# A change to a kernel

A Trainium2 kernel in raw Bass. Each change is traced through the code before it is run; then its result is given, and at the end why.

## The inputs

From the reference program:

~~~python
D_MODEL = 1024
BATCH = 1
SEQ = 1024
DEPTH = 1
DEC_BATCH = 8
DEC_SEQ = 1
PAST_LEN = 2048
PAGE_SIZE = 128
HEAD_DIM = 64
NSA_HEADS = 8
NSA_GROUPS = 2
HPG = NSA_HEADS // NSA_GROUPS
ROT_DIM = HEAD_DIM // 4
ROPE_THETA = 500000.0
CMP_BLK = 32
CMP_STRIDE = 16
CMP_HID = HEAD_DIM
SLC_BLK = 64
N_SEL = 16
WINDOW = 512
Q_BLK = 128
HG_HEADS = 4
HG_FDIM = 128
HG_IDIM = 128
HG_CHUNK = 64
D_FF = 2816
CONV_W = 3
EPS = 1e-6
NEG = -1e30
NSA_WIDTH = NSA_HEADS * HEAD_DIM
KV_WIDTH = NSA_GROUPS * HEAD_DIM
HG_FWIDTH = HG_HEADS * HG_FDIM
HG_IWIDTH = HG_HEADS * HG_IDIM
IN_SPLITS = (NSA_WIDTH, KV_WIDTH, KV_WIDTH, KV_WIDTH, KV_WIDTH, KV_WIDTH, KV_WIDTH, 3 * NSA_HEADS,
             HG_FWIDTH, HG_FWIDTH, HG_IWIDTH, HG_IWIDTH, D_MODEL, D_MODEL)
N_IN = sum(IN_SPLITS)
kernel_name = 'nsa_hgrn2_gated_hybrid_step'
~~~

The reference program's inputs, by name, type and shape:

~~~text
x_prompt: float32 [1, 1024, 1024]
x_sample: float32 [8, 1, 1024]
cache_cmp_k: float32 [1, 160, 128, 2, 64]
cache_cmp_v: float32 [1, 160, 128, 2, 64]
cache_slc_k: float32 [1, 160, 128, 2, 64]
cache_slc_v: float32 [1, 160, 128, 2, 64]
cache_win_k: float32 [1, 8, 512, 2, 64]
cache_win_v: float32 [1, 8, 512, 2, 64]
state_hgrn: float32 [1, 8, 4, 128, 128]
state_ffn_conv: float32 [1, 8, 2, 2816]
page_table: int32 [8, 16]
c_prompt: float32 [1, 1024]
c_sample: float32 [8, 1024]
ada_w: float32 [1, 1024, 6144]
ada_b: float32 [1, 6144]
norm_attn: float32 [1, 1024]
norm_ffn: float32 [1, 1024]
w_in: float32 [1, 1024, 5400]
q_gain: float32 [1, 64]
k_gain: float32 [1, 3, 64]
cmp_w1: float32 [1, 2, 2048, 64]
cmp_w2: float32 [1, 2, 64, 64]
cmp_pe: float32 [1, 2, 32, 64]
hg_lb: float32 [2, 512]
hg_norm: float32 [1, 128]
w_br_nsa: float32 [1, 512, 1024]
w_br_hg: float32 [1, 512, 1024]
w_out: float32 [1, 1024, 1024]
w_up: float32 [1, 1024, 5632]
conv_w: float32 [1, 3, 2816]
conv_b: float32 [1, 2816]
w_down: float32 [1, 2816, 1024]
~~~

## The kernel

This version passes the check below. Parts that the changes do not touch are left out, as marked.

~~~python
import math
import numpy as np
import concourse.bass as bass
import concourse.mybir as mybir
F32 = mybir.dt.float32
F32R = mybir.dt.float32r
BF16 = mybir.dt.bfloat16
I32 = mybir.dt.int32
U32 = mybir.dt.uint32
U8 = mybir.dt.uint8
ALU = mybir.AluOpType
ACT = mybir.ActivationFunctionType
AX = mybir.AxisListType
P = 128
D = 1024
KT = D // P
SEQ = 1024
NB = 8
TOK = SEQ + NB
TT = SEQ // P
CH = TOK // 3
HD = 64
NH = 8
NG = 2
HPG = NH // NG
# ... lines 26 to 36 left out
NS_S = PAST // SLC + 1
# ... lines 38 to 40 left out
FT = DFF // P
# ... lines 42 to 52 left out
        self.kind, self.t, self.h, self.lo, self.n, self.last = kind, t, h, lo, n, last
# ... lines 54 to 63 left out
        self.before = self.base + self.n
# ... lines 65 to 71 left out
    add = np.zeros((P, 2, P), np.float32)
# ... lines 73 to 107 left out
def allocate(nc):
# ... lines 109 to 126 left out
    s.identb = sb("identb", [P, P], BF16)
    s.ones = sb("ones", [P, P], F32)
    s.add = sb("add", [P, 2, P], BF16)
# ... lines 130 to 139 left out
    s.psall = nc.alloc_psum_tensor("psall", [P, 8 * 512], F32)
    s.ps = [s.psall[:, 512 * i:512 * (i + 1)] for i in range(8)]
    s.stage_sems = []
    def sem(name):
        s.stage_sems.append(nc.alloc_semaphore(name))
# ... lines 145 to 160 left out
def wait(eng, sem, value):
    if not isinstance(value, int) or value > 0:
        eng.wait_ge(sem, value)
# ... lines 164 to 176 left out
def bc(ap, shape):
    return ap.to_broadcast(list(shape))
# ... lines 179 to 186 left out
class Norm:
    def __init__(self, s, name, A, shift, t, lo, sq, logs, rstd, part, banks):
        self.s, self.A, self.shift, self.t, self.lo = s, A, shift, t, lo
        self.sq, self.logs, self.rstd, self.part, self.banks = sq, logs, rstd, part, banks
        self.squared, self.summed, self.rstd_ready = (s.sem(f"{name}_{x}") for x in ("squared", "summed", "rstd"))
        self.scaled, self.hi_ready, self.ready = (s.sem(f"{name}_{x}") for x in ("scaled", "hi", "ready"))
    def square(self, act, k):
        wait(act, self.summed, k - 1)
        act.activation(self.sq[k % 2], self.s.xT[:, k, :], ACT.Square).then_inc(self.squared, 1)
    def sum(self, pe, k):
        pe.wait_ge(self.squared, k + 1)
        for c in range(3):
            last = pe.matmul(self.s.ps[self.banks[c]][:, 0:CH], self.s.ones[:, :], self.sq[k % 2][:, c * CH:(c + 1) * CH],
                             start=(k == 0), stop=(k == KT - 1))
        last.then_inc(self.summed, 1)
    def root(self, act):
        s = self.s
        act.wait_ge(self.summed, KT)
        for c in range(3):
            last = act.activation(self.logs[:, c * CH:(c + 1) * CH], s.ps[self.banks[c]][:, 0:CH], ACT.Ln,
                                  bias=s.eps[:, 0:1], scale=1.0 / D)
        s.act_chain.link(act, last)
        act.activation(self.rstd, self.logs, ACT.Exp, scale=-0.5).then_inc(self.rstd_ready, 1)
        act.wait_ge(self.rstd_ready, 1)
    def take_high(self, act):
        s = self.s
        for k in range(KT):
            act.wait_ge(self.scaled, k + 1)
            act.activation(s.hT[:, k, 0:SEQ], self.t[:, k, 0:SEQ], ACT.Identity,
                           bias=s.mod[:, self.shift + k, 0:1]).then_inc(self.hi_ready, 1)
# ... lines 217 to 235 left out
def stage_modulation(nc, s, T, norm, projections):
# ... lines 237 to 251 left out
    with nc.Block() as block:
        @block.sync
        def _(sp):
# ... lines 255 to 257 left out
            for n in range(PANELS):
                wait(sp, panel_used, n - 3)
# ... lines 260 to 390 left out
class Splits:
    def __init__(self, s):
# ... lines 393 to 401 left out
        self.v_copied, self.v_high, self.v_low = (s.sem(f"v_{n}") for n in ("copied", "high", "low"))
# ... lines 403 to 405 left out
    def lower_keys(self, v, kind, turn):
        v.wait_ge(self.k_round, 2 * turn + 1)
        v.tensor_tensor(self.kx[kind][0:HD, :], self.raw[kind][HD:P, 0:SEQ], self.kx[kind][HD:P, :],
                        ALU.subtract).then_inc(self.k_low_x, 1)
        v.wait_ge(self.k_round, 2 * turn + 2)
        v.wait_ge(self.k_low_x, turn + 1)
        v.tensor_tensor(self.ka[kind][HD:P, :], self.raw[kind][0:HD, 0:SEQ], self.rounded[kind][0:HD, :],
                        ALU.subtract).then_inc(self.k_low_a, 1)
    def place_keys(self, act, kind, turn):
        act.wait_ge(self.k_low_a, turn + 1)
        act.activation(self.ka[kind][0:HD, :], self.rounded[kind][0:HD, :], ACT.Copy).then_inc(self.k_high, 1)
    def packed(self, part):
        heads = self.source[part].rearrange("p c k (g d) -> p (c k) g d", g=NG)
# ... lines 419 to 421 left out
    def high_values(self, act, part):
        act.wait_ge(self.v_copied, 1)
        wait(act, self.v_low, part)
        heads, packed = self.packed(part)
        act.activation(packed[:, :, :, 1, :], heads, ACT.Copy).then_inc(self.v_high, 1)
    def low_values(self, pool, part):
        pool.wait_ge(self.v_high, part + 1)
        heads, packed = self.packed(part)
        pool.tensor_tensor(packed[:, :, :, 0, :], heads, packed[:, :, :, 1, :], ALU.subtract).then_inc(self.v_low, 1)
class CompressInputs:
# ... lines 432 to 453 left out
    def index(self, v):
        ch = self.s.dve_chain
        v.wait_ge(self.paged, 32)
        ch.link(v, v.tensor_copy(self.pages_f, self.pages.bitcast(I32)))
        ch.link(v, v.tensor_scalar(self.pages_f, self.pages_f, float(SUB_PER_PAGE), self.sub[:, 0:1], ALU.mult, ALU.add))
        v.tensor_copy(self.s.gidx[:, :], self.pages_f).then_inc(self.idx_ready, 1)
def stage_token_major(nc, s, T, weights, norm, splits, inputs):
# ... lines 461 to 477 left out
    with nc.Block() as block:
# ... lines 479 to 492 left out
        def _(sp):
# ... lines 494 to 523 left out
            sp.wait_ge(splits.v_low, 2)
# ... lines 525 to 529 left out
            for b in range(3):
                sp.wait_ge(sent[b], 16 * sum((3 if u < 2 * NT else u % NT >= TT - WIN // P)
                                             for u in range(NT, 3 * NT) if u % 3 == b))
        @block.tensor
        def _(pe):
            def turn(u):
# ... lines 536 to 578 left out
        def _(act):
# ... lines 580 to 593 left out
            for u in range(UNITS):
# ... lines 595 to 638 left out
                act.activation(st[0:n, 16:24], st[0:n, 8:16], ACT.Exp, scale=-0.5).then_inc(rstd_ready, 1)
        @block.vector
        def _(v):
# ... lines 642 to 648 left out
            for u in range(3 * NT):
# ... lines 650 to 655 left out
                if g == 0:
                    kinds, heads, gain, out = NG, HPG, 0, qn[u % 3]
                elif g == 1:
                    kinds, heads, gain, out = 2, NG, 1, qn[u % 3]
                else:
                    kinds, heads, gain, out = 1, NG, 3, qn[u % 3]
# ... lines 662 to 667 left out
                v.tensor_reduce(sums, parts(sqt), AX.X, ALU.add).then_inc(summed, 1)
# ... lines 669 to 680 left out
                for kd in range(kinds):
                    row = s.gain[0:n, gain + (kd if g else 0), :].unsqueeze(1)
# ... lines 683 to 700 left out
def stage_compress(nc, s, T, splits, inputs):
# ... lines 702 to 716 left out
    def pipeline(eng, first, second, third):
        first(0, 0, NSUB_P)
        first(0, 1, NSUB_P)
        second(0, 0, NSUB_P)
        first(1, 0, NSUB_S)
        second(0, 1, NSUB_P)
        third(0, 0, NSUB_P)
        first(1, 1, NSUB_S)
        second(1, 0, NSUB_S)
        third(0, 1, NSUB_P)
        with eng.Fori(2, NB + 1) as q:
            first(q, 0, NSUB_S)
            second(q - 1, 1, NSUB_S)
            third(q - 1, 0, NSUB_S)
            first(q, 1, NSUB_S)
# ... lines 732 to 738 left out
    with nc.Block() as block:
# ... lines 740 to 744 left out
        def _(pool):
# ... lines 746 to 748 left out
            for b in range(NB):
                for a, src in enumerate((T["cache_cmp_k"], T["cache_cmp_v"])):
# ... lines 751 to 756 left out
        def _(pe):
# ... lines 758 to 769 left out
            def turn(q, a, n):
                pe.wait_ge(*((prompt_in[a], 16) if isinstance(q, int) and q == 0 else (rows_in[a], 16 * q)))
                for bank in range(4):
                    wait(pe, evac_a if bank % 2 else evac_v, 2 * (2 * q + a - 1) + bank // 2 + 1)
                    for j in range(4):
                        last = pe.transpose(s.ps[bank][:, j * P:j * P + n], rows[a][0:n, 4 * bank + j, :],
                                            s.ident[0:n, 0:n])
                    last.then_inc(turned, 1)
            def mix(q, a, n):
                pe.wait_ge(evac_a, 2 * (2 * q + a) + 2)
                pe.wait_ge(evac_v, 2 * (2 * q + a) + 2)
                wait(pe, summed, 2 * q + a - 1)
                out = view(s.ps[4 + a], 0, NG, P)[:, :, 0:n]
# ... lines 783 to 785 left out
            def make(q, a, n):
                m = n - 1
                pe.wait_ge(gelu, 2 * q + a + 1)
                wait(pe, placed, 2 * q + a - 1)
                for g in range(NG):
# ... lines 791 to 797 left out
            pipeline(pe, turn, mix, make)
        def evacuate(eng, copy, done, banks):
            def run(q, a, n):
                wait(eng, mixed, 2 * q + a - 1)
                for bank in banks:
                    eng.wait_ge(turned, 4 * (2 * q + a) + bank + 1)
                    src = view(s.ps[bank], 0, 2, 2, P)
                    for s2 in range(2):
                        for g in range(NG):
                            last = copy(pairs[a][s2 * HD:(s2 + 1) * HD, g, 2 * bank:2 * bank + 2, 0:n],
# ... lines 808 to 811 left out
        def _(act):
            act.wait_ge(pe_terms, 1)
            def lift_gelu(q, a, n):
                m = n - 1
                act.wait_ge(mixed, 2 * q + a + 1)
                wait(act, summed, 2 * q + a - 1)
                src = view(s.ps[4 + a], 0, NG, P)
                act.activation(lifted[a][0:HD, :, 0:m], src[HD:P, :, 1:n], ACT.Identity,
                               bias=pe_h[0:HD, a:a + 1]).then_inc(lift, 1)
                act.wait_ge(summed, 2 * q + a + 1)
                wait(act, made, 2 * q + a - 1)
# ... lines 823 to 827 left out
        def _(v):
# ... lines 829 to 834 left out
            def add(q, a, n):
                m = n - 1
                v.wait_ge(lift, 2 * q + a + 1)
                wait(v, gelu, 2 * q + a - 1)
                src = view(s.ps[4 + a], 0, NG, P)
                v.tensor_tensor(hid[a][0:HD, :, 0:m], src[0:HD, :, 0:m], lifted[a][0:HD, :, 0:m],
                                ALU.add).then_inc(summed, 1)
            def place(q, a, n):
                m = n - 1
                v.wait_ge(made, 2 * q + a + 1)
                if a == 0:
                    keys = s.kcT.rearrange("p q n -> p (q n)")
                    for g in range(NG):
                        half = slice(g * HD, (g + 1) * HD)
                        last = v.tensor_copy(keys[half, bass.ds(q * P, m)], s.ps[6][half, g * P:g * P + m])
                else:
                    values = s.vc.rearrange("p q n -> p (q n)")
                    last = v.tensor_copy(values[0:m, bass.ds(q * P, P)], s.ps[7][0:m, 0:P])
                last.then_inc(placed, 1)
            pipeline(v, evacuate(v, v.tensor_copy, evac_v, (0, 2)), add, place)
def stage_prompt_attention(nc, s, T, splits):
    PROB = 6656
    prob = view(s.ring, 0, PROB)
    cmp_prob = view(s.ring, PROB, NH, HD)
    kx, ka, values, v_low, k_high = splits.kx, splits.ka, splits.values, splits.v_low, splits.k_high
    split_T = [[s.work_short(1024 * i + 512 * part, 512) for part in range(2)] for i in range(3)]
    cmp_mul = view(s.work, 3072, TT, HD)
    o_low = view(s.work, 3584, 512)
    HALF = TT // 2
    q_split = [[s.work_short(6176 + 1024 * i + 512 * part, HPG, P) for part in range(2)] for i in range(2)]
    cmp_add = view(s.work, 23880, 256).bitcast(BF16).rearrange("p (t n) -> p t n", t=TT)
    cmp_add_f = view(s.ring, 0, TT, HD)
    vc_short = s.work_short(24136, NG, 2, HD)
    top = view(s.work, 24392, 4)
    total = view(s.work, 24396, 4, HPG)
# ... lines 870 to 876 stand in the diff
    vc_high, vc_split = s.sem("a_vc_high"), s.sem("a_vc_split")
    q_high_p, q_high_a, q_low_p, q_low_v = (s.sem(f"a_{n}") for n in ("q_high_p", "q_high_a", "q_low_p", "q_low_v"))
    scored, maxed, exped, inverted, normed = (s.sem(f"a_{n}") for n in ("scored", "maxed", "exped", "inverted", "normed"))
    cmp_masked, cmp_inverted, cmp_normed = s.sem("a_cmp_masked"), s.sem("a_cmp_inverted"), s.sem("a_cmp_normed")
    turned, high_done, low_done, pv = s.sem("a_turned"), s.sem("a_high"), s.sem("a_low"), s.sem("a_pv")
# ... lines 882 to 892 stand in the diff
                keys = ([None] if kind == 2 else []) + list(range(u.lo, t + 1))
                for c in keys:
                    tiles.append((u, c))
                u.last = len(tiles) - 1
                size = HPG * u.n * P
                at = 0 if at + size > PROB else at
                u.at, u.end = at, at + size
                at += size
                u.freed = max([w.last + 1 for w in units if w.at < u.end and u.at < w.end], default=0)
                u.items = ([("cmp", u, 0)] if kind == 2 and g == 0 else []) + [("head", u, j) for j in range(HPG)]
                items += u.items
                units.append(u)
    number = {(kind, u.index, j): i for i, (kind, u, j) in enumerate(items)}
    pair_items = [max(number[x[0], x[1].index, x[2]] for u in units if u.pair == p for x in u.items) for p in range(2 * TT)]
# ... lines 907 to 933 stand in the diff
            sp.dma_start(cmp_add_f, T["c_cmp_add"]).then_inc(masks_in, 16)
            sp.dma_start(cmp_mul, T["c_cmp_mul"]).then_inc(masks_in, 16)
# ... lines 936 to 942 stand in the diff
                pool.tensor_copy(buf[0][half], s.qT[half, :, cols]).then_inc(q_high_p, 1)
# ... lines 944 to 956 stand in the diff
                column = (u.g * HPG + j) * 3 + u.kind
                pool.wait_ge(inverted, heads_before[i] + 1)
                p = probability(u, j)
                pool.tensor_scalar(p, p, recip[:, u.index % 4, j:j + 1], s.gates[:, u.t, column:column + 1],
                                   ALU.mult, ALU.mult).then_inc(normed, 1)
            queries(0)
            queries(1)
            for new, old in ((T["s_wk"], T["cache_win_k"]), (T["s_wv"], T["cache_win_v"])):
# ... lines 965 to 980 stand in the diff
            pool.wait_ge(window_out, 32)
        @block.tensor
# ... lines 983 to 990 stand in the diff
                                  bc(cmp_add[:, u.t, :].unsqueeze(1), (P, HPG, HD)), start=True, stop=False)
                    for h in range(HPG):
                        for g in range(NG):
                            last = pe.matmul(ps[:, 512 * g + h * HD:512 * g + h * HD + NC_P],
                                             s.qT[g * HD:(g + 1) * HD, h, cols],
                                             s.kcT[g * HD:(g + 1) * HD, 0, 0:NC_P], start=False, stop=(h == HPG - 1))
                    last.then_inc(scored, 1)
                    return
                pe.wait_ge(q_low_p, u.pair + 1)
                pe.wait_ge(q_low_v, u.pair + 1)
# ... lines 1001 to 1017 stand in the diff
                u, c = tiles[i]
                if i == u.first:
# ... lines 1020 to 1026 stand in the diff
                else:
                    for j in range(HPG):
                        last = pe.transpose(turn_ps[i % 2][:, j * P:(j + 1) * P],
                                            probability(u, j)[:, (c - u.lo) * P:(c - u.lo + 1) * P], s.ident[:, :])
                last.then_inc(turned, 1)
            def weigh(i):
                u, c = tiles[i]
                pe.wait_ge(low_done, i + 1)
                if i == pair_first[u.pair]:
                    wait(pe, o_done, u.pair - 1)
                rows = NC_P if c is None else P
                if c is None:
                    pe.wait_ge(vc_split, 1)
                    kept = vc_short[0:NC_P, u.g].rearrange("p x d -> p (x d)")
                else:
                    pe.wait_ge(v_low, c // HALF + 1)
                    kept = values[c // HALF][:, c % HALF, u.kind - 1, u.g].rearrange("p x d -> p (x d)")
                for part in range(2):
                    last = pe.matmul(out_ps[u.pair % 2], kept, split_T[i % 3][part][0:rows],
                                     start=(i == pair_first[u.pair] and part == 0),
                                     stop=(i == pair_last[u.pair] and part == 1))
# ... lines 1048 to 1066 stand in the diff
                act.activation(buf[0][other], s.qT[half, :, cols], ACT.Copy).then_inc(q_high_a, 1)
            def exponent(i):
                kind, u, j = items[i]
                act.wait_ge(maxed, i + 1)
                if kind == "cmp":
                    flat = cmp_prob.rearrange("p h n -> p (h n)")
                    act.activation(flat, flat, ACT.Exp).then_inc(exped, 1)
                    return
# ... lines 1075 to 1082 stand in the diff
                rows = NC_P if c is None else P
                act.wait_ge(turned, i + 1)
                wait(act, pv, i - 2)
                act.activation(split_T[i % 3][0][0:rows], turn_ps[i % 2][0:rows, :], ACT.Copy).then_inc(high_done, 1)
            def lower_half(p):
                act.wait_ge(pv, pair_last[p] + 1)
                wait(act, o_done, p)
                act.activation(o_low[0:HD], out_ps[p % 2][HD:P, :], ACT.Copy).then_inc(o_half, 1)
            queries(0)
            queries(1)
            act.activation(vc_short[0:NC_P, :, 1, :], s.vc[0:NC_P, 0, :].rearrange("p (g d) -> p g d", g=NG),
# ... lines 1094 to 1116 stand in the diff
        @block.vector
# ... lines 1118 to 1124 stand in the diff
                    v.wait_ge(scored, pair_items[p - 2] + 1)
                v.tensor_tensor(buf[1][other], s.qT[half, :, cols], buf[0][half], ALU.subtract).then_inc(q_low_v, 1)
            def maximum(i):
                kind, u, j = items[i]
# ... lines 1129 to 1142 stand in the diff
                                bc(most.unsqueeze(3), (P, NG, HPG, HD)), ALU.subtract).then_inc(maxed, 1)
            def invert(i):
                kind, u, j = items[i]
                if kind == "head":
                    v.wait_ge(exped, i + 1)
                    if u.index >= 4:
# ... lines 1149 to 1156 stand in the diff
                ch.link(v, v.reciprocal(cmp_total, cmp_total))
                v.tensor_tensor(cmp_total, cmp_total, gate, ALU.mult).then_inc(cmp_inverted, 1)
            def low_part(i):
                u, c = tiles[i]
                rows = NC_P if c is None else P
                v.wait_ge(high_done, i + 1)
# ... lines 1163 to 1169 stand in the diff
            queries(0)
            queries(1)
            v.wait_ge(masks_in, 32)
            v.tensor_copy(cmp_add, cmp_add_f).then_inc(mask_cast, 1)
# ... lines 1174 to 1198 stand in the diff
def stage_decode_attention(nc, s, T, next_weights):
    ROWS = NB * NH
    BUFS = 4
    buf = [view(s.ring, 2048 * i, 16, P) for i in range(BUFS)]
    of = [(b + 2) % BUFS for b in range(NB)]
    win_keys = [view(s.ring, 512 * b, 4, P) for b in range(NB)]
    win_vals = [view(s.work, 12384 + 512 * b, 4, P) for b in range(NB)]
    SLOTS = 3
    keys_hi = [s.work_short(8256 + 1024 * i, 512) for i in range(SLOTS)]
    keys_lo = [s.work_short(8768 + 1024 * i, 512) for i in range(SLOTS)]
    q_hi, q_lo = s.work_short(11328, NB * 72), s.work_short(24536, NB * 72)
    q_own = view(s.work, 25112, NB * 72)
    rows = view(s.work, X3, 2048)[0:ROWS]
# ... lines 1212 to 1221 left out
    grp = view(s.work, Y + 448, NB * NG)
# ... lines 1223 to 1235 left out
    o_rows = view(s.work, X3, NB, P)[0:NH]
    O = s.psall[0:NH, 0:2 * 512].rearrange("p (b c) -> p b c", c=P)
# ... lines 1238 to 1242 left out
    def source(i):
        return (win_keys[i], 0, s.ps[5]) if i < NB else (buf[of[i // 4 - 2]], 4 * (i % 4), s.ps[i % 4])
    def batch(i):
        return i if i < NB else i // 4 - 2
    with nc.Block() as block:
# ... lines 1248 to 1265 left out
        def _(pool):
            def gather(src, b):
                pool.indirect_dma_start(
                    out=buf[of[b]].rearrange("p t c -> p (t c)"), out_offset=None,
                    in_=src[0].rearrange("n (j t) g d -> (n j) (t g d)", t=CMP_STRIDE),
                    in_offset=bass.IndirectOffsetOnAxis(ap=s.gidx[:, b:b + 1], axis=0)).then_inc(buf_in[of[b]], 16)
            for b in range(NB):
                if b >= 2:
                    pool.wait_ge(turned, 4 * (b - 1))
                gather(T["cache_slc_k"], b)
            for b in range(NB):
# ... lines 1277 to 1280 left out
                gather(T["cache_slc_v"], b)
        @block.tensor
        def _(pe):
# ... lines 1284 to 1290 left out
            def turn(i):
                b = batch(i)
                src, first, _ = source(i)
# ... lines 1294 to 1297 left out
                wait(pe, lo_done, i - 1)
                for k in range(4):
                    last = pe.transpose(s.ps[6 + i % 2][:, k * P:(k + 1) * P], src[:, first + k, :], s.ident[:, :])
                last.then_inc(turned, 1)
            def score(i):
                b = batch(i)
                out = source(i)[2][0:ROWS, :]
                mine = slice(b * ROWS, (b + 1) * ROWS)
                pe.wait_ge(lo_done, i + 1)
                pe.matmul(out, q_hi[:, mine], keys_hi[i % SLOTS], start=(b == 0), stop=False)
                pe.matmul(out, q_hi[:, mine], keys_lo[i % SLOTS], start=False, stop=False)
                pe.matmul(out, q_lo[:, mine], keys_hi[i % SLOTS], start=False, stop=(b == NB - 1)).then_inc(scored, 1)
# ... lines 1310 to 1324 left out
            def to_keys(n, banks, small_at):
                for k in range(n):
                    last = pe.transpose(banks[k // 8][:, (k % 8) * ROWS:(k % 8 + 1) * ROWS],
# ... lines 1328 to 1335 left out
            for i in range(STEPS):
                turn(i)
                if i >= 2:
                    score(i - 2)
# ... lines 1340 to 1345 left out
            score(STEPS - 2)
            score(STEPS - 1)
            head = lambda w, b: w[:, b * NH:(b + 1) * NH]
# ... lines 1349 to 1351 left out
            for b in range(NB):
                pe.matmul(O[:, b, :], head(cmp_pT[0:NC_S], b), s.vc[0:NC_S, 1 + b, :], start=(b % 4 == 0), stop=False,
# ... lines 1354 to 1378 left out
        def _(act):
# ... lines 1380 to 1388 left out
            for i in range(STEPS):
                act.wait_ge(turned, i + 1)
                wait(act, scored, i - SLOTS + 1)
# ... lines 1392 to 1398 left out
        def _(v):
# ... lines 1400 to 1437 left out
            mine, other = bc(imp.unsqueeze(2), (ROWS, NS_S, NS_S)), bc(imp.unsqueeze(1), (ROWS, NS_S, NS_S))
# ... lines 1439 to 1452 left out
            def softmax_start(n, kind):
                new = st[:, 2 + kind:3 + kind]
# ... lines 1455 to 1458 left out
            def softmax_end(n, kind):
                new = st[:, 2 + kind:3 + kind]
# ... lines 1461 to 1480 left out
            after = {1: compressed_rows, 4: compressed_scale, 7: compressed_weights, 11: importance, 12: window_start,
# ... lines 1482 to 1537 left out
def stage_hgrn(nc, s, T, first_weights, next_weights):
# ... lines 1539 to 1543 left out
    X = [view(s.work, 21360, SEQ), view(s.work, 22384, SEQ), view(s.ring, 4096, SEQ)]
# ... lines 1545 to 1562 left out
    diff, exped, x_ready, dec_exped = s.sem("g_diff"), s.sem("g_exped"), s.sem("g_x_ready"), s.sem("g_dec_exped")
    level, picked = s.sem("g_level"), s.sem("g_picked")
# ... lines 1565 to 1583 left out
    with nc.Block() as block:
# ... lines 1585 to 1600 left out
        def _(pool):
            def load_states(h):
                wait(pool, states_out, 32 * h)
                wait(pool, dec_out, h)
# ... lines 1605 to 1609 left out
            def centre(h, u):
                bp = b[h % 2][:, 0:SEQ]
                pool.wait_ge(scanned, h + 1)
                if u in (0, 1, 2):
                    wait(pool, level, OUTS * (h - 1) + 5 + u)
# ... lines 1615 to 1629 left out
                else:
                    pool.wait_ge(oh_done, h + 1)
                    pairs = bp.rearrange("p (b m) -> p b m", m=2)
                    pool.tensor_tensor(X[2][:, 0:SEQ // 2], pairs[:, :, 1], pairs[:, :, 0], ALU.subtract).then_inc(diff, 1)
# ... lines 1634 to 1641 left out
            for n in range(LAST):
# ... lines 1643 to 1654 left out
                elif u == 3:
                    centre(h, 4)
                    pool.wait_ge(dec_in, 32 * (h + 1))
                    pool.tensor_tensor(vb, vb, bc(k[h % 2][:, SEQ:TOK].unsqueeze(2), (P, NB, P)), ALU.mult).then_inc(vb_ready, 1)
                elif u == 4:
                    centre(h, 5)
                    pool.wait_ge(dec_exped, h + 1)
                    pool.tensor_tensor(state, state, bc(dec_d.unsqueeze(2), (P, NB, P)), ALU.mult).then_inc(state_scaled, 1)
# ... lines 1663 to 1677 left out
        def _(pe):
            def project(n):
# ... lines 1680 to 1686 left out
                wait(pe, evac, n - 1)
# ... lines 1688 to 1692 left out
            def decay_level(h, u):
                o = OUTS * h + u
                pe.wait_ge(x_ready, LEVELS * h + u + 1)
                wait(pe, picked, o - 2)
# ... lines 1697 to 1705 left out
            def diagonal(h):
                for half in range(2):
                    o = OUTS * h + LEVELS + half
                    pe.wait_ge(picked, o - 2)
# ... lines 1710 to 1714 left out
            def attend(h, u):
                p = h % 2
                if u <= 6:
                    if u == 3:
                        pe.wait_ge(kd_ready, h + 1)
                        wait(pe, o_read, h)
# ... lines 1721 to 1733 left out
                if u == 7:
# ... lines 1735 to 1740 left out
                    pe.wait_ge(picked, OUTS * (h + 1))
# ... lines 1742 to 1765 left out
        def _(act):
            ch = s.act_chain
            def exponent(h, u):
                x = X[(0, 1, 2, 1, 0, 1, 2)[u]]
                act.wait_ge(diff, 8 * h + (0, 1, 2, 4, 5, 6, 7)[u] + 1)
                if u == 6:
                    act.activation(x[:, 0:SEQ // 2], x[:, 0:SEQ // 2], ACT.Exp).then_inc(exped, 1)
                    return
                m = 64 >> u
                act.activation(early(x, m), early(x, m), ACT.Exp, scale=-1.0)
                act.activation(late(x, m), late(x, m), ACT.Exp).then_inc(exped, 1)
            def evacuate(n):
# ... lines 1778 to 1780 left out
                if kind == 0:
                    if c == 0 and r >= 2:
                        act.wait_ge(diff, 8 * (r - 1))
                    act.activation(b[p][:, cols], src, ACT.Exp, scale=-1.0).then_inc(evac, 1)
# ... lines 1785 to 1789 left out
                else:
                    if c == 0 and r >= 1:
                        wait(act, o_read, r - 1)
                        wait(act, dec_done, r - 1)
# ... lines 1794 to 1796 left out
                    act.activation(k[1 - p][:, cols], src, ACT.Exp, scale=-1.0).then_inc(evac, 1)
                if c == 2 and kind != 1:
# ... lines 1799 to 1801 left out
                    act.activation(x, x, ACT.Exp, scale=-1.0).then_inc(done, 1)
            def attend(h, u):
                p = h % 2
                if u == 0:
                    act.wait_ge(scanned, h + 1)
                    wait(act, state_scaled, h)
                    act.activation(dec_d, b[p][:, SEQ:TOK], ACT.Exp).then_inc(dec_exped, 1)
                if u <= 2:
                    exponent(h, u)
                if u == 2:
                    act.wait_ge(diff, 8 * h + 4)
                    act.activation(X[0], X[0], ACT.Exp, scale=-1.0).then_inc(exped, 1)
                    exponent(h, 3)
                if u == 3:
                    act.wait_ge(level, OUTS * h + 3)
                    act.activation(X[2], b[p][:, 0:SEQ], ACT.Exp).then_inc(exped, 1)
# ... lines 1818 to 1822 left out
                if u == 8:
                    act.wait_ge(dec_sum, h + 1)
                    ch.link(act, act.activation(lnd, s.ps[5][:, NB:2 * NB], ACT.Ln, bias=s.eps[:, 0:1], scale=1.0 / P))
                    act.activation(rstd_d, lnd, ACT.Exp, scale=-0.5).then_inc(rstd_d_ready, 1)
            def square_output(h):
                act.wait_ge(o_ready, h + 1)
                wait(act, o_scaled, h)
# ... lines 1830 to 1834 left out
                act.activation(rstd, lnv, ACT.Exp, scale=-0.5).then_inc(rstd_ready, 1)
            act.preload_act_table_set(SAFE)
            act.wait_ge(lb_sub, 1)
            act.activation(st[:, 8:16], st[:, 8:16], ACT.Exp).then_inc(lb_exp, 1)
# ... lines 1839 to 1850 left out
        def _(v):
# ... lines 1852 to 1854 left out
            pair = st[:, 8:16].rearrange("p (a r) -> p a r", a=2)
# ... lines 1856 to 1861 left out
            v.tensor_tensor(pair, rows, bc(most.unsqueeze(1), (P, 2, 4)), ALU.subtract).then_inc(lb_sub, 1)
# ... lines 1863 to 1889 left out
            def pick(h, u):
                o = OUTS * h + u
                v.wait_ge(level, o + 1)
                wait(v, picked, o)
                m = 64 >> u
                dst = AT.rearrange("p c (b h m) -> p c b h m", h=2, m=m)[:, :, :, 1, :]
                mask = masks[:, u, :].rearrange("p (b m) -> p b m", m=m).unsqueeze(1)
                src = s.ps[2 + o % 3].rearrange("p (c b m) -> p c b m", c=TT, m=m)
                v.copy_predicated(dst, bc(mask, (P, TT, 64 // m, m)), src).then_inc(picked, 1)
            def pick_diagonal(h):
                for half in range(2):
                    o = OUTS * h + LEVELS + half
                    v.wait_ge(level, o + 1)
                    v.wait_ge(picked, OUTS * h + LEVELS)
                    mask = masks[:, 7:9, :].rearrange("p a n -> p (a n)").unsqueeze(1)
                    v.copy_predicated(AT[:, 4 * half:4 * half + 4, :], bc(mask, (P, 4, P)),
                                      view(s.ps[2 + o % 3], 0, 4, P)).then_inc(picked, 1)
            def weigh(h, u):
                p = h % 2
                x = X[(0, 1, 2, 1, 0, 1, 2)[u]]
                v.wait_ge(exped, 9 * h + (0, 1, 2, 4, 6, 7, 8)[u] + 1)
                if u == 6:
                    half = x[:, 0:SEQ // 2]
                    v.tensor_tensor(half, half, late(q[p][:, 0:SEQ], 1)[:, :, 0], ALU.mult).then_inc(x_ready, 1)
                    return
                m = 64 >> u
                v.tensor_tensor(early(x, m), early(x, m), early(k[p][:, 0:SEQ], m), ALU.mult)
                v.tensor_tensor(late(x, m), late(x, m), late(q[p][:, 0:SEQ], m), ALU.mult).then_inc(x_ready, 1)
            def attend(h, u):
# ... lines 1919 to 1923 left out
                if u == 3:
                    v.wait_ge(exped, 9 * h + 4)
                    v.tensor_tensor(X[0], X[0], k[p][:, 0:SEQ], ALU.mult).then_inc(kd_ready, 1)
# ... lines 1927 to 1932 left out
                if u == 4:
                    v.wait_ge(exped, 9 * h + 6)
                    v.tensor_copy(dec, chunks(X[2])[:, :, P - 1])
                    v.tensor_tensor(s.oH[:, h, 0:SEQ], q[p][:, 0:SEQ], X[2], ALU.mult).then_inc(oh_done, 1)
                if u == 6:
                    v.wait_ge(updates, h + 1)
                    wait(v, states_out, 32 * h)
# ... lines 1940 to 2123 left out
def stage_out_projection(nc, s, T, norm):
# ... lines 2125 to 2134 left out
    with nc.Block() as block:
# ... lines 2136 to 2153 left out
        def _(pe):
            for n in range(KT):
# ... lines 2156 to 2168 left out
                for c in range(3 if n else 0):
                    cols = slice(c * CH, (c + 1) * CH)
                    wait(pe, added, 3 * n + c - BANKS + 1)
# ... lines 2172 to 2229 left out
def stage_ffn(nc, s, T, up_weights, norm):
# ... lines 2231 to 2263 left out
    with nc.Block() as block:
# ... lines 2265 to 2365 left out
        def _(act):
# ... lines 2367 to 2370 left out
            def body(g, par, up, down):
                for h in range(2 if up else 0):
# ... lines 2373 to 2384 left out
                    tap, bias = conv[:, bass.ds(2 * FT + f, 1)], conv[:, bass.ds(3 * FT + f, 1)]
                    act.wait_ge(v_read, 3 * f + 1)
                    act.activation(y[:, 0:SEQ], u[:, 2:SEQ + 2], ACT.Identity, scale=tap, bias=bias)
                    act.activation(y[:, SEQ:TOK], tails[:, bass.ds(10 * f + 2, NB)], ACT.Identity, scale=tap,
                                   bias=bias).then_inc(conv_a, 1)
# ... lines 2390 to 2482 left out
def stage_output(nc, s, T):
# ... lines 2484 to 2486 left out
    with nc.Block() as block:
        @block.tensor
        def _(pe):
            for t in range(TT + 1):
                n = rows_of(t)
                for half in range(2):
                    g = 2 * t + half
                    wait(pe, done[half], t - 3)
# ... lines 2495 to 2498 left out
        def copy_half(eng, copy, half):
            for t in range(TT + 1):
                n = rows_of(t)
                eng.wait_ge(turned, 2 * t + half + 1)
                wait(eng, sent[t % 2], 16 * (t // 2))
# ... lines 2504 to 2574 left out
~~~

## The check

Each version is built for the chip and then run in the instruction-level simulator with its race detector on. The run must end, and the outputs must be finite and agree with the reference within bounds. A version can fail by a data race, a semaphore race, a deadlock, NaN or inf, wrong values, a read of memory that it has not written, or a refusal by the build. The simulator fills memory that was never written with NaN and refuses most reads of bytes that still belong to an earlier tile. The race detector takes semaphore waits and drains, with what follows from them, as order. Queue order serves between TensorE's matmuls and transposes, except in the row-tile case below; on another engine it does not order a compute instruction's write after an earlier compute instruction's read, whatever the distance. It also counts as data races, when nothing orders them, two engines on one PSUM bank and 32-partition quadrant, reads included; two matmuls from different row tiles of one tiling mode into one bank and quadrant; and two Pool instructions in which different Q7 cores both read or both write the same 16 partitions, the cores being counted from each operand's start partition. A wait on an engine's compute instruction covers its earlier compute instructions. Most reads of SBUF or PSUM bytes last written under another tensor's name are refused, padding included.

## Change 1, to the kernel above

~~~diff
--- before.py
+++ after.py
@@ -870,7 +870,6 @@
     recip = view(s.work, 24412, 4, HPG)
     cmp_top = view(s.work, 24428, NH)
     cmp_total = view(s.work, 24436, NH)
-    score = [s.psall[:, 1024 * i:1024 * (i + 1)] for i in range(2)]
     turn_ps = [s.ps[4], s.ps[5]]
     out_ps = [s.ps[6], s.ps[7]]
     masks_in, mask_cast, window_out = s.sem("a_masks"), s.sem("a_mask_cast"), s.sem("a_window_out")
@@ -882,11 +881,11 @@
     o_half, o_done, o_moved = s.sem("a_o_half"), s.sem("a_o_done"), [s.sem(f"a_o_moved_{e}") for e in "pav"]
     units, tiles, items = [], [], []
     at = 0
-    for t in range(TT):
+    for turn_t, t in enumerate(reversed(range(TT))):
         for g in range(NG):
             for kind in (1, 2):
                 u = Core()
-                u.t, u.g, u.kind, u.pair = t, g, kind, 2 * t + g
+                u.t, u.g, u.kind, u.pair, u.row = t, g, kind, 2 * turn_t + g, turn_t
                 u.lo = 0 if kind == 1 else max(0, t - WIN // P)
                 u.n = t + 1 - u.lo
                 u.index, u.first = len(units), len(tiles)
@@ -907,27 +906,44 @@
     pair_first = [min(u.first for u in units if u.pair == p) for p in range(2 * TT)]
     pair_last = [max(u.last for u in units if u.pair == p) for p in range(2 * TT)]
     heads_before = [sum(k == "head" for k, _, _ in items[:i]) for i in range(len(items) + 1)]
-    plan = []
-    AHEAD = 7
-    nxt, q_next = 0, 2
-    for i, (u, c) in enumerate(tiles):
-        if q_next < 2 * TT and pair_items[q_next - 2] < nxt:
-            plan.append(("queries", q_next))
-            q_next += 1
-        for k in range(2 * HPG):
-            if nxt == len(items):
-                break
-            new = items[nxt][1]
-            if not (new.index <= u.index or (k < 2 and new.first <= i + AHEAD and new.freed <= i)):
-                break
-            assert new.pair < q_next
-            plan.append(("score", nxt))
-            nxt += 1
-        plan.append(("tile", i))
-    def place(u):
-        return 512 - P * ((u.n + 1) // 2) if u.n > 4 else 0
+    SCORE_BANKS = 4
+    banks, freed_by = [], []
+    bank = 0
+    for i, (kind, u, j) in enumerate(items):
+        size = 1 if kind == "head" and u.n <= 4 else 2
+        bank = 0 if bank + size > SCORE_BANKS else bank
+        freed_by.append(max((w + 1 for w, (b, z) in enumerate(banks) if b < bank + size and bank < b + z), default=0))
+        banks.append((bank, size))
+        bank = (bank + size) % SCORE_BANKS
+    LOOK, SPACE, LEAST, SPARE = 4.0, 1.0, 0.5, 2.0
+    begins = []
+    for i, (kind, u, j) in enumerate(items):
+        later = len(u.items) - 1 - u.items.index(items[i])
+        p = max(u.first - LOOK - later * SPACE, begins[-1] + LEAST if begins else -LOOK * HPG, u.freed - SPARE)
+        begins.append(max(min(p, u.first - 0.1 + 0.0001 * i), u.freed - 0.9))
+    def of_items(name, after, before=None, picked=("cmp", "head")):
+        steps = []
+        for i, (kind, u, j) in enumerate(items):
+            if kind in picked:
+                p = begins[i] + after
+                steps.append((p if before is None else min(p, u.first + before + 0.0001 * i), name, i))
+        return steps
+    def of_tiles(name, after):
+        return [(i + after, name, i) for i in range(len(tiles))]
+    def of_pairs(name, after):
+        return [(pair_last[p] + after, name, p) for p in range(2 * TT)]
+    def of_queries(after):
+        return [(begins[pair_items[p - 2]] + after, "queries", p) for p in range(2, 2 * TT)]
+    def in_order(*steps):
+        return [(name, i) for _, name, i in sorted(sum(steps, []))]
+    def scores_of(i):
+        b, z = banks[i]
+        return s.psall[:, 512 * b:512 * (b + z)]
     def probability(u, j):
         return prob[:, u.at + j * u.n * P:u.at + (j + 1) * u.n * P]
+    def token_cols(p):
+        t = TT - 1 - p // 2
+        return slice(t * P, (t + 1) * P)
     with nc.Block() as block:
         @block.sync
         def _(sp):
@@ -936,7 +952,7 @@
         @block.gpsimd
         def _(pool):
             def queries(p):
-                g, cols, buf = p % 2, slice(p // 2 * P, (p // 2 + 1) * P), q_split[p % 2]
+                g, cols, buf = p % 2, token_cols(p), q_split[p % 2]
                 half = slice(g * HD, (g + 1) * HD)
                 if p >= 2:
                     pool.wait_ge(scored, pair_items[p - 2] + 1)
@@ -944,13 +960,15 @@
                 pool.wait_ge(q_high_p, p + 1)
                 pool.tensor_tensor(buf[1][half], s.qT[half, :, cols], buf[0][half], ALU.subtract).then_inc(q_low_p, 1)
                 pool.wait_ge(q_low_p, p + 1)
+            def mask(i):
+                u = items[i][1]
+                pool.wait_ge(exped, i + 1)
+                pool.tensor_tensor(cmp_prob, cmp_prob, bc(cmp_mul[:, u.t, :].unsqueeze(1), (P, NH, HD)),
+                                   ALU.mult).then_inc(cmp_masked, 1)
             def normalise(i):
                 kind, u, j = items[i]
                 if kind == "cmp":
-                    pool.wait_ge(exped, i + 1)
-                    pool.tensor_tensor(cmp_prob, cmp_prob, bc(cmp_mul[:, u.t, :].unsqueeze(1), (P, NH, HD)),
-                                       ALU.mult).then_inc(cmp_masked, 1)
-                    pool.wait_ge(cmp_inverted, u.t + 1)
+                    pool.wait_ge(cmp_inverted, u.row + 1)
                     pool.tensor_tensor(cmp_prob, cmp_prob, bc(cmp_total.unsqueeze(2), (P, NH, HD)),
                                        ALU.mult).then_inc(cmp_normed, 1)
                     return
@@ -965,16 +983,19 @@
                 pool.dma_start(new[0, :, 0:WIN - 1].rearrange("b t g d -> b (t g d)"),
                                old[0, :, 1:WIN].rearrange("b t g d -> b (t g d)")).then_inc(window_out, 16)
             heads = cmps = 0
-            for what, i in plan:
-                if what == "queries":
-                    pool.wait_ge(v_low, 2)
+            pool.wait_ge(v_low, 2)
+            for what, i in in_order(of_items("mask", 1.7, picked=("cmp",)), of_items("normalise", 1.6, picked=("head",)),
+                                    of_items("normalise", 2.8, picked=("cmp",)), of_queries(2.9)):
+                if what == "mask":
+                    mask(i)
+                elif what == "normalise":
+                    normalise(i)
+                    heads += items[i][0] == "head"
+                    cmps += items[i][0] == "cmp"
+                else:
                     wait(pool, normed, heads)
                     wait(pool, cmp_normed, cmps)
                     queries(i)
-                elif what == "score":
-                    normalise(i)
-                    heads += items[i][0] == "head"
-                    cmps += items[i][0] == "cmp"
             pool.wait_ge(o_done, 2 * TT)
             pool.tensor_copy(s.oN[:, 3, 0:SEQ], s.qT[:, 3, 0:SEQ]).then_inc(o_moved[0], 1)
             pool.wait_ge(o_moved[0], 1)
@@ -983,8 +1004,8 @@
         def _(pe):
             def scores(i):
                 kind, u, j = items[i]
-                wait(pe, exped, i - 1)
-                ps, cols = score[i % 2], slice(u.t * P, (u.t + 1) * P)
+                wait(pe, exped, freed_by[i])
+                ps, cols = scores_of(i), slice(u.t * P, (u.t + 1) * P)
                 if kind == "cmp":
                     for g in range(NG):
                         pe.matmul(ps[:, 512 * g:512 * g + 256], s.identb[:, :],
@@ -1001,17 +1022,16 @@
                 pe.wait_ge(q_high_a, u.pair + 1)
                 keys = (kx if u.g else ka)[u.kind - 1]
                 q_hi, q_lo = (part[:, j, :] for part in q_split[u.pair % 2])
-                begin = place(u)
-                for c0, c1 in ((0, u.n),) if u.n <= 4 else ((0, (u.n + 1) // 2), ((u.n + 1) // 2, u.n)):
+                for c0, c1 in ((0, u.n),) if u.n <= 4 else ((0, 4), (4, u.n)):
                     diag, far = c1 == u.n, u.kind == 2 and u.t >= WIN // P and c0 == 0
-                    out = ps[:, begin + c0 * P:begin + c1 * P]
+                    out = ps[:, c0 * P:c1 * P]
                     moving = keys[:, (u.lo + c0) * P:(u.lo + c1) * P]
                     pe.matmul(out, q_hi, moving, start=True, stop=False)
                     last = pe.matmul(out, q_lo, moving, start=False, stop=not (diag or far))
                     if far:
-                        last = pe.matmul(ps[:, begin:begin + P], s.identb[:, :], s.add[:, 1, :], start=False, stop=not diag)
+                        last = pe.matmul(ps[:, 0:P], s.identb[:, :], s.add[:, 1, :], start=False, stop=not diag)
                     if diag:
-                        last = pe.matmul(ps[:, begin + (u.n - 1) * P:begin + u.n * P], s.identb[:, :], s.add[:, 0, :],
+                        last = pe.matmul(ps[:, (u.n - 1) * P:u.n * P], s.identb[:, :], s.add[:, 0, :],
                                          start=False, stop=True)
                 last.then_inc(scored, 1)
             def turn(i):
@@ -1020,7 +1040,7 @@
                     pe.wait_ge(normed, HPG * (u.index + 1))
                 wait(pe, low_done, i - 1)
                 if c is None:
-                    pe.wait_ge(cmp_normed, u.t + 1)
+                    pe.wait_ge(cmp_normed, u.row + 1)
                     for j in range(HPG):
                         last = pe.transpose(turn_ps[i % 2][0:NC_P, j * P:(j + 1) * P],
                                             cmp_prob[:, u.g * HPG + j, 0:NC_P], s.ident[:, :])
@@ -1048,19 +1068,17 @@
                 last.then_inc(pv, 1)
             pe.wait_ge(mask_cast, 1)
             pe.wait_ge(k_high, 2)
-            for what, i in plan:
-                if what == "score":
+            for what, i in in_order(of_items("scores", 0.5, -0.05), of_tiles("turn", 0.0), of_tiles("weigh", 2.4)):
+                if what == "scores":
                     scores(i)
-                elif what == "tile":
+                elif what == "turn":
                     turn(i)
-                    if i >= 2:
-                        weigh(i - 2)
-            weigh(len(tiles) - 2)
-            weigh(len(tiles) - 1)
+                else:
+                    weigh(i)
         @block.scalar
         def _(act):
             def queries(p):
-                g, cols, buf = p % 2, slice(p // 2 * P, (p // 2 + 1) * P), q_split[p % 2]
+                g, cols, buf = p % 2, token_cols(p), q_split[p % 2]
                 half, other = slice(g * HD, (g + 1) * HD), slice((1 - g) * HD, (2 - g) * HD)
                 if p >= 2:
                     act.wait_ge(scored, pair_items[p - 2] + 1)
@@ -1075,8 +1093,7 @@
                 wait(act, turned, u.freed)
                 if u.index >= 4:
                     act.wait_ge(inverted, HPG * (u.index - 4) + j + 1)
-                begin = place(u)
-                act.activation(probability(u, j), score[i % 2][:, begin:begin + u.n * P], ACT.Exp, bias=top[:, i % 4:i % 4 + 1],
+                act.activation(probability(u, j), scores_of(i)[:, 0:u.n * P], ACT.Exp, bias=top[:, i % 4:i % 4 + 1],
                                accum_out=total[:, u.index % 4, j:j + 1]).then_inc(exped, 1)
             def high_part(i):
                 u, c = tiles[i]
@@ -1094,23 +1111,16 @@
                            ACT.Copy).then_inc(vc_high, 1)
             act.wait_ge(mask_cast, 1)
             act.wait_ge(v_low, 2)
-            waiting = []
-            for what, i in plan:
-                if what == "queries":
+            for what, i in in_order(of_items("exponent", 1.8, 0.45), of_tiles("high_part", 0.5), of_pairs("lower_half", 3.6),
+                                    of_queries(2.9)):
+                if what == "exponent":
+                    exponent(i)
+                elif what == "high_part":
+                    high_part(i)
+                elif what == "lower_half":
+                    lower_half(i)
+                else:
                     queries(i)
-                elif what == "score":
-                    if len(waiting) == 2:
-                        exponent(waiting.pop(0))
-                    waiting.append(i)
-                elif what == "tile":
-                    while waiting and items[waiting[0]][1].index <= tiles[i][0].index:
-                        exponent(waiting.pop(0))
-                    high_part(i)
-                    while waiting:
-                        exponent(waiting.pop(0))
-                    if i >= 2 and i - 2 in pair_last:
-                        lower_half(pair_last.index(i - 2))
-            lower_half(2 * TT - 1)
             act.wait_ge(o_done, 2 * TT)
             act.activation(s.oN[:, 2, 0:SEQ], s.qT[:, 2, 0:SEQ], ACT.Copy).then_inc(o_moved[1], 1)
             act.wait_ge(o_moved[1], 1)
@@ -1118,7 +1128,7 @@
         def _(v):
             ch = s.dve_chain
             def queries(p):
-                g, cols, buf = p % 2, slice(p // 2 * P, (p // 2 + 1) * P), q_split[p % 2]
+                g, cols, buf = p % 2, token_cols(p), q_split[p % 2]
                 half, other = slice(g * HD, (g + 1) * HD), slice((1 - g) * HD, (2 - g) * HD)
                 v.wait_ge(q_high_p, p + 1)
                 if p >= 2:
@@ -1129,14 +1139,13 @@
                 v.wait_ge(scored, i + 1)
                 wait(v, exped, i - 3)
                 if kind == "head":
-                    begin = place(u)
-                    v.tensor_reduce(top[:, i % 4:i % 4 + 1], score[i % 2][:, begin:begin + u.n * P], AX.X, ALU.max,
+                    v.tensor_reduce(top[:, i % 4:i % 4 + 1], scores_of(i)[:, 0:u.n * P], AX.X, ALU.max,
                                     negate=True).then_inc(maxed, 1)
                     return
-                if u.t:
+                if u.row:
                     old = units[u.index - 2]
                     v.wait_ge(turned, old.first + 1)
-                heads = score[i % 2].rearrange("p (g j n) -> p g j n", g=NG, n=HD)[:, :, 0:HPG]
+                heads = scores_of(i).rearrange("p (g j n) -> p g j n", g=NG, n=HD)[:, :, 0:HPG]
                 most = cmp_top.rearrange("p (g j) -> p g j", g=NG)
                 ch.link(v, v.tensor_reduce(most, heads, AX.X, ALU.max))
                 v.tensor_tensor(cmp_prob.rearrange("p (g j) n -> p g j n", g=NG), heads,
@@ -1149,8 +1158,8 @@
                         v.wait_ge(normed, HPG * (u.index - 4) + j + 1)
                     v.reciprocal(recip[:, u.index % 4, j:j + 1], total[:, u.index % 4, j:j + 1]).then_inc(inverted, 1)
                     return
-                v.wait_ge(cmp_masked, u.t + 1)
-                wait(v, cmp_normed, u.t)
+                v.wait_ge(cmp_masked, u.row + 1)
+                wait(v, cmp_normed, u.row)
                 gate = s.gates[:, u.t, :].rearrange("p (h c) -> p h c", c=3)[:, :, 0]
                 ch.link(v, v.tensor_reduce(cmp_total, cmp_prob, AX.X, ALU.add))
                 ch.link(v, v.tensor_scalar(cmp_total, cmp_total, 1e-30, None, ALU.max))
@@ -1163,7 +1172,7 @@
                 hi, lo = (x[0:rows] for x in split_T[i % 3])
                 v.tensor_tensor(lo, turn_ps[i % 2][0:rows, :], hi, ALU.subtract).then_inc(low_done, 1)
             def gather(p):
-                g, cols = p % 2, slice(p // 2 * P, (p // 2 + 1) * P)
+                g, cols = p % 2, token_cols(p)
                 v.wait_ge(o_half, p + 1)
                 v.tensor_tensor(s.qT[g * HD:(g + 1) * HD, :, cols], view(out_ps[p % 2], 0, HPG, P)[0:HD],
                                 o_low[0:HD].rearrange("p (j n) -> p j n", j=HPG), ALU.add).then_inc(o_done, 1)
@@ -1174,25 +1183,19 @@
             v.wait_ge(vc_high, 1)
             v.tensor_tensor(vc_short[0:NC_P, :, 0, :], s.vc[0:NC_P, 0, :].rearrange("p (g d) -> p g d", g=NG),
                             vc_short[0:NC_P, :, 1, :], ALU.subtract).then_inc(vc_split, 1)
-            waiting = []
-            for what, i in plan:
-                if what == "queries":
+            for what, i in in_order(of_items("maximum", 0.8, 0.54), of_items("invert", 2.0, 0.56, picked=("head",)),
+                                    of_items("invert", 3.1, 0.56, picked=("cmp",)), of_tiles("low_part", 0.6),
+                                    of_pairs("gather", 4.2), of_queries(3.4)):
+                if what == "maximum":
+                    maximum(i)
+                elif what == "invert":
+                    invert(i)
+                elif what == "low_part":
+                    low_part(i)
+                elif what == "gather":
+                    gather(i)
+                else:
                     queries(i)
-                elif what == "score":
-                    maximum(i)
-                    waiting.append(i)
-                elif what == "tile":
-                    mine = [w for w in waiting if items[w][1].index <= tiles[i][0].index]
-                    waiting = [w for w in waiting if w not in mine]
-                    for w in mine:
-                        invert(w)
-                    low_part(i)
-                    for w in waiting:
-                        invert(w)
-                    waiting = []
-                    if i >= 2 and i - 2 in pair_last:
-                        gather(pair_last.index(i - 2))
-            gather(2 * TT - 1)
             v.wait_ge(o_done, 2 * TT)
             v.tensor_copy(s.oN[:, 0:2, 0:SEQ], s.qT[:, 0:2, 0:SEQ]).then_inc(o_moved[2], 1)
             v.wait_ge(o_moved[2], 1)
~~~

### Trace

1. Hunks in order.
   - The fixed `score` pair of two-bank views is removed.
   - Units run with `t` reversed; `u.pair` follows `turn_t`, and `u.row` is new.
   - `plan` and `place` go. A ring of 4 score banks arrives (`banks`, `freed_by`), with `begins`, the position lists `of_items`/`of_tiles`/`of_pairs`/`of_queries`, `in_order`, `scores_of` and `token_cols`.
   - Pool: `mask` is split from `normalise`, and `v_low` is waited for up front.
   - PE: waits `exped` at `freed_by[i]`, splits wide rows at column block 4, and runs a new order with weigh at i+2.4.
   - ACT and DVE: new orders, with `u.row` in the cmp counts.

2. Does every count wait still see increments in index order? `begins` must rise. Its upper cap is `u.first - 0.1 + 0.0001*i`, and its floor is `u.freed - 0.9`. Since `freed` is at most `first`, the floor stays under the cap. Unless capped, each item is at least 0.5 after the last, and the caps themselves rise. The `before` caps rise too. So `scored`, `maxed`, `exped`, `inverted` and `normed` count in item order, while the cmp sems have their own counts indexed by `u.row`.

3. Firsts and ring spans. t=7: firsts 0, 8, 14, 22, spans 0-4096, 4096-6656, 0-4096, 4096-6656, freed 0, 0, 8, 14. t=4: firsts 78, 83, 89, 94, freed 72, 78, 83, 89. t=3: 100, 104, 109, 113, freed 94, 100, 100, 104. t=0: 142, 143, 145, 146, freed 128, 128, 132, 132, and the tile total is 148. `begins`:
   - t=7: -0.9, -0.4, -0.0998, -0.0997, then 0.4003, 1, 2, 3, 4.
   - t=4, second unit: 77.1, 77.6, 78.1, 78.6, 79.1.
   - t=0: 135.5, 136, 137, 138; 138.5 to 140.5; 141 to 142.5; 143 to 144.5.

4. Score banks. For t>=4 every item has size 2, so items alternate banks 0-1 and 2-3 and `freed_by` is i-1, meaning item i-2 is exponentiated. There are 4*17 = 68 such items, an even number, so t=3 starts at bank 0. Heads there take banks 0, 1, 2, 3; cmp takes 0-1; its heads take 2, 3, 0, 1; the cursor returns to an even bank, so two-bank items never straddle. The latest earlier user is then i-3 or i-4 (i-2 once, at the transition). A head's bank is read by DVE, then by ACT after `maxed`, and PE rewrites only after `exped`. For cmp, DVE alone reads PSUM, and `exped` follows `maxed`. That closes reuse and engine collisions, since different live items sit in different banks.

5. Wide rows. For n=5, t>=4, blocks 0..3 fill 512 columns, exactly bank one, and block 4 starts bank two at column 512. Each range opens with `start=True`. The far mask goes to `ps[:, 0:P]` in the first group and the diagonal to `(u.n - 1) * P` in the second. `stop` is set on the last matmul of each. With n=8 the ranges are 4+4. DVE and ACT read `0:u.n*P`, all written. The cmp view keeps 1024 columns for its rearrange.

6. Can the first unit deadlock? PE scores at -0.4 and three near -0.05, all before turn(0). DVE maxima are at -0.1, 0.4, 0.54, 0.54; ACT exponents about 0.45, before high_part(0) at 0.5; inverts 0.56, before low_part(0) at 0.6. Pool normalises all four before mask(4) at 2.1. scores(2) needs only exponent(0). The chain to `normed >= 4` is free.

7. A bank wait placed before its exponent: t=4, third item of the second unit, has scores at 78.6 and needs the exponent at 78.9. What ACT holds ahead is high_part(78) at 78.5, needing turn(78) at 78.0, already issued. A blocking tile k would need 78.6 < k < 78.4, which is empty. The gap for i-2 is at least 1.0 without caps, so this holds generally; lower_half likewise needs a weigh that comes earlier. Where earlier items are capped, in the first unit, their exponents sit at 0.45 and the next scores at 0.9.

8. DVE maximum(j) ahead of an invert that turn(first) needs, with scores(j) behind that turn? This asks for b_j in about (first-0.5, first-0.24]. At first=89 the item at 88.6 qualifies: scores 89.1, maximum 89.4. The unit's own last item began at 85 and its invert is at 87.0, ahead. At first=100 the item is 99.6; its counterpart invert is at 98. The last unit, first=146, has b=144.5, invert 146.5, after turn(146) in position, but DVE holds only low_part(145) and earlier work before it, with no later scores. It closes.

9. Pool order. Cmp normalise at +2.8 waits for a DVE invert at +3.1, and head normalise at +1.6 waits for +2.0. Shifting the whole Pool list by 0.41 gives mask 2.11, heads 2.01, cmp 3.21, queries 3.31; DVE's cmp invert is 3.1 and its queries 3.4, so the positions agree. A later unit's head could precede a cmp normalise only with b_j < b_cmp+1.2, but four own heads put it at least 2.5 later, because no cmp is capped (the tightest is 138.5 against 143). Queries for pair p are ready near +3.4 after pair p-2's last item; its first head's scores are no sooner than +5.

10. Buffers. `split_T[i%3]`: ACT waits `pv` i-2, that is weigh(i-3), at position i-0.6 against i+0.5. `turn_ps` is guarded by `low_done` i-1. `out_ps`: weigh of a pair's first tile waits for gather of pair-2; the tightest positions are last+6.4 against last+4.2. `o_low` is guarded by `o_done` p. Probability space: exponent waits `turned` at `u.freed`, and the turn of that unit had waited for Pool's `normed`. `top` is covered by `exped` i-3; `total` and `recip` by the index-4 waits.

11. Cmp buffers: the next `cmp_prob` write waits for turn of `units[u.index-2]`, the previous row's g=1, kind 2 unit, whose first tile is the cmp tile and the last reader. Positions: t=0 maximum 139.3 against turn 139. `if u.row:` correctly skips the first row. `cmp_total` waits `cmp_normed` at row. Between mask and normalise, the chain `cmp_masked`, invert, `cmp_inverted` orders Pool against itself.

12. Reversed tokens: p=0 gives t=7, matching `u.t`. Keys are complete by `k_high` 2, values by the per-half `v_low` wait. gather(p) overwrites `qT` only in its own half and columns, after `pv`; PE's cmp read of both halves came earlier, in the g=0 pair. The `v_low` wait on Pool cannot hang: ACT's context already waits for 2, and SP did so in the token-major stage.

13. Operands keep their engines: Pool touches only SBUF, and no new tensor is allocated. The riskiest access is PE rewriting a score bank under the ring, closed by `wait(pe, exped, freed_by[i])` with the schedule gaps of step 7. No fault was found; the forecast is a pass, with residual risk in the hand-placed orders.

Verdict before the run: it passes the check (chance of passing: 88 in 100).

### Result

The version passed the check.

## Why change 1 passed

A near version deadlocked:

~~~text
DeadlockException: Deadlock detected!
simulate(): machine quiescent with 14 timeline(s) still parked — deadlock:
  Core 0: DVE waits for PL, PL waits for DVE.
  The program has branches, so an instruction said to be still to come may never run.
  Core 0: DVE is stuck at I-8344 (EventSemaphore, just before kernel.py:1136): a_q_high_p (Sem174) is 12 and must be >= 13. PL I-3760 (TensorCopy, kernel.py:959) would add 1, but comes 2 instructions after I-3756, where PL is stuck; 3 more instructions would add to it.
[cut]
~~~

From that version to this one:

~~~diff
--- before.py
+++ after.py
@@ -1186,5 +1186,5 @@
             for what, i in in_order(of_items("maximum", 0.8, 0.54), of_items("invert", 2.0, 0.56, picked=("head",)),
                                     of_items("invert", 3.1, 0.56, picked=("cmp",)), of_tiles("low_part", 0.6),
-                                    of_pairs("gather", 4.2), of_queries(2.92)):
+                                    of_pairs("gather", 4.2), of_queries(3.4)):
                 if what == "maximum":
                     maximum(i)
~~~

The easiest place to break is the relative order of the Pool and DVE lists, because each engine waits on the other. Pool's `normalise` waits on `inverted`, and DVE's `queries` waits on `q_high_p`.

Pair 10's last item begins at 117 and the next head at 118, a gap of 1.0. Pool places that head's `normalise` at 119.6, before its `queries` for pair 12 at 119.9. DVE places the head's `invert` at 120.0.

With `of_queries(2.92)` the DVE query step stood at 119.92, ahead of that invert. DVE then waited for `a_q_high_p` to reach 13, while Pool, very likely in the head's `inverted` wait, never reached the copy. The message agrees: the count is 12, and Pool is stuck 2 instructions before the TensorCopy that would add 1. It does not print Pool's semaphore.

`of_queries(3.4)` puts the DVE query step at 120.4, after the invert. In general, a head that Pool normalises before queries begins less than 1.3 after the pair's last item, so its invert falls before +3.3. A cmp falls before +3.2. The rule comes from the code: in-order waits on two engines must admit one common order.

The trace in hindsight. Step 9 decided it: its shift of 0.41 gives Pool heads 2.01, cmp 3.21 and queries 3.31, against DVE's 2.0, 3.1 and 3.4. Against the near version's 2.92, the 3.31 falls on the wrong side. Recounting confirms the begins of step 3, the bank ring of step 4 (68 two-bank items, then reuse at i-3 or i-4, with i-2 once) and the 139.3 against 139 of step 11. Step 9 did not name the gap of 1.0, first met after pair 10 and met again after pair 11 and, to the second head, after pairs 12 and 13, where the margin is thinnest, but its shift covers it. The pass settles step 13's doubt about the hand-placed orders for the simulator; no chip run is shown.

To carry over. When per-engine orders are built from hand-set positions, check every pair of engines that wait on each other for one shift that puts each signal before its wait, and test it at the actual gaps between items, here 1.0 after pair 10.
